# A change to a kernel

A Trainium2 kernel in raw Bass. Each change is traced through the code before it is run; then its result is given, and at the end why.

## The inputs

From the reference program:

~~~python
D_MODEL = 1024
BATCH = 1
SEQ = 256
DEPTH = 2
HEAD_DIM = 64
NA_HEADS = 8
DIFF_HEADS = 4
GQA_Q_HEADS = 8
GQA_KV_HEADS = 2
BRANCH_WIDTH = 512
N_BRANCHES = 3
D_FF = 2816
GRID_W = 64
NA_WIN_ROWS = 8
NA_WIN_COLS = 16
WINDOW = 128
BLOCK = 128
T5_BUCKETS = 32
T5_MAX_DIST = 128
T5_HEADS = DIFF_HEADS + GQA_Q_HEADS
NEG_INF = -1e30
EPS = 1e-6
PROJ_SPLITS = (
    NA_HEADS * HEAD_DIM, NA_HEADS * HEAD_DIM, NA_HEADS * HEAD_DIM,
    DIFF_HEADS * 2 * HEAD_DIM, DIFF_HEADS * 2 * HEAD_DIM, DIFF_HEADS * 2 * HEAD_DIM,
    GQA_Q_HEADS * HEAD_DIM, GQA_KV_HEADS * HEAD_DIM, GQA_KV_HEADS * HEAD_DIM,
)
W_IN_COLS = sum(PROJ_SPLITS)
PROJ_OFFSETS = tuple(sum(PROJ_SPLITS[:i + 1]) for i in range(len(PROJ_SPLITS) - 1))
CHUNK = 64
N_MEM = 256
N_A_LAYERS = DEPTH // 2
N_B_LAYERS = DEPTH - N_A_LAYERS
MAIN_WIDTH = 3 * D_MODEL // 4
MEM_WIDTH = D_MODEL // 4
MIX_WIDTH = MAIN_WIDTH + MEM_WIDTH
HG_HEAD_DIM = 128
HG_HEADS = MAIN_WIDTH // HG_HEAD_DIM
MEM_HEADS = 4
def setup_inputs(seed=0):
    out = dict(first_inputs(seed))
    for name, value in second_inputs(seed + 1).items():
        if name != "x":
            out[name + "_2"] = value
    return out
def setup_inputs(seed=0):
    import zlib
    import numpy as np
    out = dict(_drawn_inputs(seed))
    spreads = {}
    factors = {'b_gate': 8.0,
     'na_rpb': 3.627,
     'diff_subln_g': 3.693,
     'gqa_sink': 8.0,
     'ffn1_norm_2': 4.724,
     'mix_norm_2': 3.891,
     'mem_norm_2': 8.0,
     'mem_q_gain_2': 8.0,
     'mem_k_gain_2': 8.0,
     'hgrn_o_gain_2': 5.566,
     'fox_q_gain_2': 25.037,
     'kv_norm_2': 8.0,
     'fox_f_bias_2': 5.952,
     'fox_k_gain_2': 21.96,
     'ffn2_norm_2': 5.561}
    for name, (base, spread) in spreads.items():
        noise = np.random.default_rng([zlib.crc32(name.encode()), seed]).standard_normal(out[name].shape)
        drawn = base * np.exp(spread * noise) if base else spread * noise
        out[name] = __import__('jax').numpy.asarray(drawn.astype(out[name].dtype))
    for name, factor in factors.items():
        out[name] = (out[name] * factor).astype(out[name].dtype)
    return out
~~~

## The kernel

This version passes the check below. Parts that the changes do not touch are left out, as marked.

~~~python
import math
from contextlib import ExitStack
import numpy as np
import concourse.bass as bass
from concourse import mybir
F32 = mybir.dt.float32
F32R = mybir.dt.float32r
ALU = mybir.AluOpType
ACT = mybir.ActivationFunctionType
AX_X = mybir.AxisListType.X
P = 128
D_MODEL = 1024
SEQ = 256
# ... lines 14 to 17 left out
TT = SEQ // P
HD = 64
EPS = 1e-6
SCALE = HD ** -0.5
# ... lines 22 to 25 left out
AHEAD = 2
FFN_SLOTS = FT + FT // 2
C_ID, C_BLK, C_PRE, C_ONE, C_NAM, C_SEG, C_LEFT, C_HM, C_CAUS, C_HOT, C_GM, C_END = np.cumsum(
    [0, P, P, P, P, GRID_W, 7 * P, P, 7 * HD, TT * SEQ, 512, 512]).tolist()
R_NORM, R_FINAL, R_FFN1, R_MIX, R_MEM, R_KV, R_FFN2 = 0, 48, 56, 72, 88, 104, 112
R_BG, R_LB, R_HG, R_SUB, R_MQ, R_MK, R_FQ, R_FK, R_FB, R_BOTH, R_EPS = 0, 48, 54, 55, 57, 59, 61, 62, 63, 64, 72
def constants():
# ... lines 33 to 45 left out
    c[:, C_HM + 6 * HD:C_HM + 7 * HD] = np.tile(np.eye(HD), (2, 1))
# ... lines 47 to 76 left out
        self.fill = [0] * 8
        self.o = 0
        self.link = 0
    def use(self, bank):
        self.fill[bank] += 1
        return self.fill[bank]
# ... lines 83 to 91 left out
def mixed_transformer(nc, A, C, out):
# ... lines 93 to 115 left out
    MIX_STEPS = [6, 8, 9, 11, 12, 13, 15, 16, 18, 19, 21, 22, 24, 25, 26]
    V_SLOTS = {4: 0, 5: 2, 10: 4, 11: 6, 14: 8}
    MEM_UNITS = [("mem", j, j * P) for j in range(2)]
    FOX_UNITS = [("mem", j) for j in range(2)] + [("fox", j) for j in range(6)]
# ... lines 120 to 151 left out
    with ExitStack() as ctx:
# ... lines 153 to 162 left out
        sq = sb("sq", [P, KT, SEQ])
# ... lines 164 to 169 left out
        epsc = sb("epsc", [P, 1])
        memk = sb("memk", [P, DEPTH, 2, SEQ])
        memv = sb("memv", [P, DEPTH, TT, 2 * P])
        negm = sb("negm", [P, 2, 2, TT])
        ssum = sb("ssum", [P, 2, 2, TT])
# ... lines 175 to 181 left out
        qn = sb("qn", [P, 2, SEQ])
# ... lines 183 to 192 left out
        K = 1024
# ... lines 194 to 240 left out
        Lf = at("Lf", 30 * K, [P, 2, 2, TT, SEQ])
# ... lines 242 to 246 left out
        fln = at("fln", 44 * K, [P, TT, P])
# ... lines 248 to 250 left out
        ps = ctx.enter_context(nc.psum_tensor("ps", [P, 8, 512], F32))
# ... lines 252 to 269 left out
        filled = [sem(f"filled{i}") for i in range(8)]
        drained = [sem(f"drained{i}") for i in range(8)]
        l_ready, p_exp, p_ready = sem("l_ready"), sem("p_exp"), sem("p_ready")
        y_hi, y_lo = sem("y_hi"), sem("y_lo")
        qn_sq, qn_rs, qn_done = sem("qn_sq"), sem("qn_rs"), sem("qn_done")
# ... lines 275 to 372 left out
        def _(pool):
            n = Place()
            nc.gpsimd.memset(rows[:, :, :], 0.0).then_inc(zeroed, 1)
            nc.gpsimd.memset(epsc[:, :], EPS).then_inc(zeroed, 1)
# ... lines 377 to 384 left out
            pool.dma_start(lamp[:, :, :, :], bass.AP(lam.tensor, 0, [[0, P], [4 * HD, DEPTH], [HD, 4], [1, HD]])).then_inc(vec_in, 16)
# ... lines 386 to 396 left out
            for kind, *arg in PLAN:
                if kind == "mix":
                    l = arg[0]
                    s = 24 * l
                    for u, (what, j, _) in enumerate(MIX_UNITS):
                        for c in range(1 if what == "diff" else 2):
                            r = n_bias % 4
                            if n_bias >= 4:
                                pool.wait_ge(l_ready, freed[n_bias - 4])
# ... lines 406 to 433 left out
        def _(pe):
# ... lines 435 to 502 left out
            def slot(g, gr, e, er, rhs, nts=(0, 1), hooks=None, waits=None):
# ... lines 504 to 541 left out
            def qk_norm(src=qn, b=7):
                n.q += 1
                pe.wait_ge(qn_sq, n.q)
                fill(b)
                mm(ps[:, b, :], blk, src[:, :, :].rearrange("p a n -> p (a n)"), start=True, stop=True).then_inc(filled[b], 1)
            def unit_steps(units, L, PT, queries, keys, values, ready):
                turned = {}
                u0 = n.u
# ... lines 550 to 575 left out
                def turn(u, c):
                    if 0 <= u < len(units) and not (c and units[u][0] == "diff"):
                        if c == 0:
                            pe.wait_ge(p_ready, u0 + u + 1)
# ... lines 580 to 588 left out
            for kind, *arg in PLAN:
# ... lines 590 to 637 left out
                elif kind == "ffn":
# ... lines 639 to 656 left out
                    def gate_totals():
# ... lines 658 to 662 left out
                        mm(ps[:, 5, 12:24], pre, fln[:, 1, f12], start=False, stop=True).then_inc(filled[5], 1)
# ... lines 664 to 728 left out
                elif kind == "mix":
# ... lines 730 to 736 left out
                    for s in range(27):
                        step = MIX_STEPS.index(s) if s in MIX_STEPS else None
# ... lines 739 to 837 left out
                elif kind == "hgrn":
                    e0 = n.e
                    def head(what, hh, t):
                        if what == "turn":
                            pe.wait_ge(summed, e0 + 3 * (hh // 2) + 3)
                            pe.wait_ge(lf_done, hh // 2 + 1)
# ... lines 844 to 858 left out
                        elif what == "scores":
                            pe.wait_ge(hx_ready, 2 * hh + t + 1)
# ... lines 861 to 872 left out
                        elif what == "sums":
                            pe.wait_ge(hs_ready, hh + 1)
# ... lines 875 to 900 left out
                    for s in range(2, 13):
                        if s == 2:
                            qk_norm()
                        hooks = {2 * p + 1: (lambda p=p: turn_at(s, p)) for p in range(3)}
# ... lines 905 to 909 left out
                elif kind == "kv":
                    e0 = n.e
                    duo(n.g, n.e, hkv, h_in, 6)
                    for s in range(2, 7):
                        def between():
# ... lines 915 to 917 left out
                            if s in (3, 5):
                                qk_norm(qn if s == 3 else sq[:, 6:8, :])
                        slot(n.g + s, n.g + s, n.e + s, n.e + s, hkv, nts=(1,) if s == 6 else (0, 1), hooks={3: between})
                    n.g += 7
                    n.e += 7
                elif kind == "fox":
                    q0 = n.q
                    turned_fill, av_fill = {}, {}
                    def scores(u):
                        if not 0 <= u < len(FOX_UNITS):
                            return
                        what, j = FOX_UNITS[u]
                        pe.wait_ge(qn_done, q0 + u // 2 + 1)
                        queries, keys = (fqm[:, j, :], memk[:, 1, j, :]) if what == "mem" else (fq[:, j, :], fk[:, j, :])
                        for c in range(2):
                            rows_ = slice(HD * c, HD * c + HD)
                            fill(4 + c)
                            mm(ps[:, 4 + c, 0:SEQ], queries[rows_, P:], keys[rows_, :], start=True, stop=True)
                            m = SEQ if what == "mem" else P
                            mm(ps[:, 4 + c, SEQ:SEQ + m], queries[rows_, 0:P], keys[rows_, 0:m], start=True, stop=True)\
                                .then_inc(filled[4 + c], 1)
                    def turned(u):
                        if not 0 <= u < len(FOX_UNITS):
                            return
                        pe.wait_ge(p_ready, u0 + u + 1)
                        blocks = [(0, 1), (0, 0), (1, 1), (1, 0)] if FOX_UNITS[u][0] == "mem" else [(0, 1), (0, 0), (1, 0)]
                        for c in range(2):
                            fill(6 + c)
                            for i, (t, a) in enumerate(blocks):
                                last = nc.tensor.transpose(ps[:, 6 + c, i * P:(i + 1) * P], Lf[:, u % 2, c, a, t * P:(t + 1) * P], ident)
                            last.then_inc(filled[6 + c], 1)
                        turned_fill[u] = n.fill[6], n.fill[7]
                    def values(u):
                        if not 0 <= u < len(FOX_UNITS):
                            return
                        what, j = FOX_UNITS[u]
# ... lines 954 to 957 left out
                        v_ = memv[:, 1] if what == "mem" else fv
                        for c in range(2):
                            o = ps[HD * c:HD * c + HD, 2, 0:SEQ]
                            col = slice(j * P + HD * c, j * P + HD * c + HD)
                            pt = PTf[:, u % 2, c].rearrange("p t q -> p (t q)")
                            mm(o, v_[:, 0, col], pt[:, 0:SEQ], start=True, stop=False, skip_group_check=True)
                            m = 0 if what == "mem" else P
                            last = mm(o[:, m:], v_[:, 1, col], pt[:, SEQ:2 * SEQ - m], start=False, stop=True, skip_group_check=True)
                        last.then_inc(filled[2], 1)
                    u0 = n.u
                    narrow_duo(n.g, h, h_in, 6)
                    for s in range(2, 7):
                        i = 2 * (s - 3)
                        def norm_of(s_):
                            if s_ == 2:
                                pe.wait_ge(summed, n.e + 2)
                                qk_norm(qn, 3)
                            elif s_ in (3, 4):
                                qk_norm(qn if s_ == 3 else sq[:, 6:8, :], 3)
                        def third():
                            turned(i - 1)
                            norm_of(s)
# ... lines 980 to 986 stand in the diff
                    n.g += 7
                    n.e += 7
                    n.u += 8
                elif kind == "store":
# ... lines 991 to 998 left out
        def _(act_e):
# ... lines 1000 to 1002 left out
            def load_log():
                nc.scalar.preload_act_table_set("natural_log")
            def split(g, gr):
                if isinstance(g, int) and g >= TOTAL:
                    return
                act_e.wait_ge(raw_in[gr % RING], 4 * g + (16 - 4 * (gr % RING)))
                if not isinstance(g, int) or g >= RING:
                    act_e.wait_ge(slot_done, g - (RING - 1))
                fn(whi[:, gr % RING, :], raw[:, gr % RING, :], ACT.Copy).then_inc(hi_done, 1)
            stats_due = []
            def mean_log():
                n.use(4)
                act_e.wait_ge(filled[4], n.fill[4])
                if stats_due and stats_due[0] == "both":
                    fn(rstd[:, :], ps[:, 4, 0:SEQ], ACT.Ln, bias=gain(1, R_EPS), scale=1.0 / D_MODEL)
                    fn(rstdf[:, :], ps[:, 4, SEQ:], ACT.Ln, bias=epsc[:, 0:1], scale=1.0 / D_MODEL).then_inc(drained[4], 1)
                else:
                    fn(rstd[:, :], ps[:, 4, 0:SEQ], ACT.Ln, bias=epsc[:, 0:1], scale=1.0 / D_MODEL).then_inc(drained[4], 1)
            def mean_root():
                act_e.wait_ge(drained[4], n.fill[4])
                fn(rstd[:, :], rstd[:, :], ACT.Exp, scale=-0.5).then_inc(rstd_ready, 1)
                if stats_due.pop() == "both":
                    fn(rstdf[:, :], rstdf[:, :], ACT.Exp, scale=-0.5).then_inc(final_rstd, 1)
            def norm_pair(j, row, x=None, src=xT, dst=h):
                act_e.wait_ge(x_ready, (n.x if x is None else x) + j + 1)
                for k in (2 * j, 2 * j + 1):
                    last = fn(dst[:, k, 0:SEQ], src[:, k, :], ACT.Copy, scale=gain(0, row + k))
                last.then_inc(h_hi, 1)
            def squares(j, x=None):
                act_e.wait_ge(x_ready, (n.x if x is None else x) + j + 1)
                fn(sq[:, 2 * j:2 * j + 2, :], xT[:, 2 * j:2 * j + 2, :], ACT.Square).then_inc(sq_ready, 1)
            def copy_out(g, c, e, er, only=None):
# ... lines 1035 to 1040 left out
                if only is not None:
# ... lines 1042 to 1046 left out
            def rsqrt(dst, srcs, width, drains, done):
                load_log()
                for b, (d, src) in zip(drains, srcs):
                    act_e.wait_ge(filled[b], n.fill[b])
                    fn(d, src, ACT.Ln, bias=epsc[:, 0:1], scale=1.0 / width).then_inc(drained[b], 1)
                for b in drains:
                    act_e.wait_ge(drained[b], n.fill[b])
                fn(dst, dst, ACT.Exp, scale=-0.5).then_inc(done, 1)
            def qk_norm(src, ready):
                qk_squares(src, ready)
                qk_roots()
# ... lines 1058 to 1063 left out
            def qk_roots(dst=qn, b=7):
                n.use(b)
                flat = dst[:, :, :].rearrange("p a n -> p (a n)")
                rsqrt(flat, [(flat, ps[:, b, :])], HD, [b], qn_rs)
            def rows_out(dst, src, b=6, scale=1.0):
                n.use(b)
                act_e.wait_ge(filled[b], n.fill[b])
                fn(dst, src, ACT.Copy, scale=scale).then_inc(drained[b], 1)
            def unit_steps(units, L, PT, y, ytile):
                s0 = n.s
                def mid(k):
                    if k < len(units):
                        n.use(4)
                        n.use(5)
                        for c in range(2):
                            act_e.wait_ge(l_ready, s0 + 2 * k + c + 1)
                            if units[k][0] == "gqa":
                                fn(esnk[:, k % 2, c, :], esnk[:, k % 2, c, :], ACT.Exp)
                            for a in range(TT):
                                last = fn(L[:, k % 2, c, a, :], L[:, k % 2, c, a, :], ACT.Exp, bias=negm[:, k % 2, c, a:a + 1],
                                          accum_out=ssum[:, k % 2, c, a:a + 1])
                        last.then_inc(p_exp, 1)
# ... lines 1086 to 1104 left out
            for kind, *arg in PLAN:
                if kind == "start":
                    def token_sums(i):
                        act_e.wait_ge(nat_in[i], 16)
                        for t in range(TT):
                            fn(junk[:, :], natl[:, i, t, :], ACT.Square, accum_out=ssq[:, 2 * i + t:2 * i + t + 1]).then_inc(ssq_done, 1)
# ... lines 1111 to 1120 left out
                    fn(ssq[:, :], ssq[:, :], ACT.Ln, bias=epsc[:, 0:1], scale=1.0 / D_MODEL).then_inc(ssq_done, 1)
                    act_e.wait_ge(ssq_done, 5)
                    fn(ssq[:, :], ssq[:, :], ACT.Exp, scale=-0.5).then_inc(ssq_done, 1)
# ... lines 1124 to 1149 left out
                elif kind == "stats":
                    load_log()
# ... lines 1152 to 1159 left out
                elif kind == "ffn":
# ... lines 1161 to 1169 left out
                    def pair(i, j):
# ... lines 1171 to 1176 left out
                        split(g + 2 + AHEAD, gr + 2 + AHEAD)
                        act_e.wait_ge(prod_ready, q0 + i + 1)
                        fn(act[:, bass.ds(2 * i, 2), 0:SEQ], accT[:, (c + 1) % 2], ACT.Copy).then_inc(act_hi, 1)
                        if not isinstance(i, int) or i < FT // 2 - 1:
                            copy_out(g + 2, c, e + 2, er)
                            split(g + 3 + AHEAD, gr + 3 + AHEAD)
                    split(n.g + AHEAD, n.g + AHEAD)
                    copy_out(n.g, n.c, n.e, n.e)
                    split(n.g + 1 + AHEAD, n.g + 1 + AHEAD)
                    ring_loop(act_e, FT // 2, pair, peel=0 if q0 else 2)
                    if n.f == 0:
                        rows_out(memv[:, 1].rearrange("p t n -> p (t n)"), ps[:, 6, :])
                        load_log()
                        for l, b in enumerate((7, 5)):
                            n.use(b)
                            act_e.wait_ge(filled[b], n.fill[b])
                            fn(qm[:, l].rearrange("p a n -> p (a n)"), ps[:, b, :], ACT.Ln, bias=epsc[:, 0:1], scale=1.0 / HD)\
# ... lines 1194 to 1196 left out
                        fn(qm[:, :], qm[:, :], ACT.Exp, scale=-0.5).then_inc(mk_rs, 1)
                        act_e.wait_ge(lb_ready, 1)
                        for l in range(DEPTH):
                            fn(lamw[:, l, 2:4], lamw[:, l, 0:2], ACT.Exp)
                        fn(lbc[:, 1, :], lbc[:, 0, :], ACT.Exp).then_inc(small_exp, 1)
                    if arg[0] == 6:
                        act_e.wait_ge(fz_ready, 1)
                        fn(fz[:, 1, :], fz[:, 0, :], ACT.Abs).then_inc(fz_log, 1)
                        act_e.wait_ge(fz_log, 1)
                        fn(fz[:, 1, :], fz[:, 1, :], ACT.Exp, scale=-1.0).then_inc(fz_log, 1)
                        act_e.wait_ge(fz_log, 2)
# ... lines 1208 to 1214 stand in the diff
                    n.f += 1
                    if arg[0] == 4:
                        n.x += 4
# ... lines 1218 to 1228 stand in the diff
                                for j in pair:
                                    norm_pair(j, arg[1], dst=hkv if arg[0] == 5 else h)
                            if arg[0] != 7:
                                for j in pair:
                                    squares(j)
# ... lines 1234 to 1236 left out
                elif kind == "mix":
                    l = arg[0]
                    mid, end = unit_steps(MIX_UNITS, Lmix, PTmix, ymix, lambda k: k)
                    def gate(s):
                        if s >= 15:
                            t = accT[:, (n.c + s) % 2]
                            act_e.wait_ge(acc_free, n.e + s + 1)
                            for i in range(2):
                                last = fn(t[:, i, :], t[:, i, :], ACT.Tanh, scale=0.5,
                                          bias=gain(1, R_BG + 24 * l + 2 * (s - 15) + i))
# ... lines 1247 to 1249 left out
                    for s in range(27):
                        split(n.g + s + AHEAD, n.g + s + AHEAD)
                        gate(s - 1)
                        if s - 1 in V_SLOTS:
                            v = V_SLOTS[s - 1]
                            m = P if s == 15 else 2 * P
                            rows_out(vnat[:, :, v * P:v * P + m], ps[:, 6, 0:TT * m].rearrange("p (t n) -> p t n", t=TT))
# ... lines 1257 to 1269 left out
                elif kind == "branch":
                    Lw = Lmix[:, 0].rearrange("p c a n -> p (c a n)")
                    for s in range(6):
                        split(n.g + s + AHEAD, n.g + s + AHEAD)
# ... lines 1274 to 1285 left out
                            fn(mrg[:, j:j + 4, 0:SEQ], gates[:, 8 + j:12 + j, :], ACT.Copy).then_inc(h_hi, 2)
                    n.g += 6
                    n.e += 6
                    n.h += 1
                elif kind == "out":
# ... lines 1291 to 1298 stand in the diff
                                split(n.g + 2, n.g + 2)
                                split(n.g + 3, n.g + 3)
                            copy_out(n.g + s, n.c + s, n.e + s, n.e + s)
                            guard[(n.c + s) % 2] = (x_ready, n.x + s + 1)
                        if s == 2:
# ... lines 1304 to 1313 left out
                elif kind == "hgrn":
                    def head(what, hh, t):
                        if what == "turn":
                            rows_out(hnat[:, hh % 2].rearrange("p a n -> p (a n)"), ps[:, 2, :], 2)
                        elif what == "decay":
                            for b in range(2):
                                n.use(4 + b)
                                act_e.wait_ge(filled[4 + b], n.fill[4 + b])
                                fn(hD[:, t, 4 * b:4 * b + 4, :].rearrange("p a n -> p (a n)"), ps[:, 4 + b, :],
                                   ACT.Exp).then_inc(drained[4 + b], 1)
# ... lines 1324 to 1327 left out
                        elif what == "sums":
                            n.use(3)
                            act_e.wait_ge(filled[3], n.fill[3])
                            root = hroot if hh // 2 == 1 else sq[:, 6:8, :]
                            if hh == 4:
                                act_e.wait_ge(hn_mul, 1)
                            fn(sq[:, hh, :], ps[:, 3, P:3 * P], ACT.Copy)
                            fn(root[:, hh % 2, :], ps[:, 3, P:3 * P], ACT.Square).then_inc(drained[3], 1)
                        else:
                            root = hroot if hh == 1 else sq[:, 6:8, :]
# ... lines 1338 to 1353 left out
                    for s in range(13):
                        split(n.g + s + AHEAD, n.g + s + AHEAD)
# ... lines 1356 to 1368 left out
                        elif s:
                            load_log()
                            act_e.wait_ge(f_gate, hp + 1)
                            fn(hlf[:, hp % 2], hlf[:, hp % 2], ACT.Ln).then_inc(lf_done, 1)
                        turn_at(s, 3)
                        if s == 1:
                            qk_roots()
# ... lines 1376 to 1384 left out
                elif kind == "kv":
                    for s in range(7):
                        split(n.g + s + AHEAD, n.g + s + AHEAD)
                        if s == 4:
                            qk_roots()
                        if s in (4, 5):
                            v = 2 * P * (s - 4)
                            rows_out(fv[:, :, v:v + 2 * P], ps[:, 6, :].rearrange("p (t n) -> p t n", t=TT))
                        if s == 6:
                            qk_roots(sq[:, 6:8, :])
# ... lines 1395 to 1405 left out
                    n.e += 7
                    n.c += 7
                elif kind == "fox":
                    s0 = n.s
# ... lines 1410 to 1427 stand in the diff
                        m = 2 * SEQ if FOX_UNITS[u][0] == "mem" else SEQ + P
                        for c in range(2):
                            rows_out(PTf[:, u % 2, c].rearrange("p t q -> p (t q)")[:, 0:m], ps[:, 6 + c, 0:m], 6 + c)
                    def upper_out(u):
                        if not 0 <= u < len(FOX_UNITS):
                            return
                        what, j = FOX_UNITS[u]
                        n.use(2)
                        if what == "mem":
                            act_e.wait_ge(filled[2], n.fill[2])
                            fn(yf[:, 6 + j, 0:SEQ], ps[:, 2, 0:SEQ], ACT.Copy).then_inc(y_hi, 1)
                        else:
                            act_e.wait_ge(drained[2], n.fill[2])
                            fn(yf[:, j, 0:SEQ], sq[:, j, :], ACT.Copy).then_inc(y_hi, 1)
                    def step(i):
                        exps(i)
# ... lines 1444 to 1469 stand in the diff
                            fn(t, t, ACT.Tanh, scale=0.5).then_inc(z_post, 1)
                            n.post += 1
                    guard[:] = [None, None]
                    n.g += 7
# ... lines 1474 to 1484 left out
        def _(dve):
            n = Place()
            v = nc.vector
            def link(ins):
                n.link += 1
                ins.then_inc(dve_link, 1)
                dve.wait_ge(dve_link, n.link)
            def split(g, gr):
                if isinstance(g, int) and g >= TOTAL:
                    return
                dve.wait_ge(hi_done, g + 1)
                v.tensor_tensor(wlo[:, gr % RING, :], raw[:, gr % RING, :], whi[:, gr % RING, :].bitcast(F32), ALU.subtract)\
                    .then_inc(lo_done, 1)
            def acc(er):
                return ps[:, 2 * (er % 2):2 * (er % 2) + 2, 0:SEQ]
            def add_up(dst, c, e, er, cr=None, scaled=True, root=None):
                dve.wait_ge(acc_copied, c + 1)
                v.tensor_tensor(dst, acc(er), accT[:, (c if cr is None else cr) % 2], ALU.add).then_inc(summed, 1)
# ... lines 1503 to 1505 left out
                if root is None:
                    dve.wait_ge(rstd_ready, n.n)
                v.tensor_tensor(dst, dst, rstd2 if root is None else root, ALU.mult).then_inc(acc_free, 1)
# ... lines 1509 to 1515 left out
            def sum_squares(j, weighted=False):
                n.squares += 1
                dve.wait_ge(sq_ready, n.squares)
                if weighted:
                    for i in range(2):
# ... lines 1521 to 1523 left out
                        else:
                            ins = v.scalar_tensor_tensor(sqw[:, i, :], sq[:, k, :], gain(1, R_BOTH + k), sqw[:, i, :], ALU.mult, ALU.add)
                    link(ins)
# ... lines 1527 to 1532 left out
            def qk_norm(dst, g_col, src=qn, b=7):
                n.q += 1
                n.use(b)
                dve.wait_ge(qn_rs, n.q)
                v.scalar_tensor_tensor(dst, dst, g_col, src[:, :, :], ALU.mult, ALU.mult).then_inc(qn_done, 1)
# ... lines 1538 to 1540 left out
            def unit_steps(units, L, y, ytile, layer=0):
                u0, s0 = n.u, n.s
                turned = {}
                def mid(k):
                    if 0 <= k - 3 < len(units) and units[k - 3][0] != "diff":
                        lower_part(k - 3)
                    if k < len(units):
                        kind, j, _ = units[k]
                        for c in range(2):
# ... lines 1550 to 1559 left out
                            else:
# ... lines 1561 to 1570 left out
                                ins = v.scalar_tensor_tensor(L[:, k % 2, c], src.rearrange("p (a n) -> p a n", a=TT), SCALE,
# ... lines 1572 to 1582 left out
                            ins.then_inc(l_ready, 1)
                def end(k):
# ... lines 1585 to 1589 left out
                    if k < len(units):
                        kind = units[k][0]
                        dve.wait_ge(p_exp, u0 + k + 1)
# ... lines 1593 to 1601 left out
                        if kind == "diff":
                            link(ins)
                            for a in range(TT):
                                ins = v.scalar_tensor_tensor(L[:, k % 2, 0, a, :], L[:, k % 2, 1, a, :], r[:, 1, a:a + 1],
# ... lines 1606 to 1646 left out
            for kind, *arg in PLAN:
                if kind == "start":
# ... lines 1649 to 1674 left out
                    v.memset(ssum[:, 0, 0, :], 0.0).then_inc(drained[3], 1)
# ... lines 1676 to 1691 left out
                    v.memset(ssum[:, 0, 1, :], 0.0).then_inc(drained[5], 1)
# ... lines 1693 to 1715 left out
                elif kind == "ffn":
# ... lines 1717 to 1744 left out
                    def gate_rows(heads):
                        for hh in heads:
# ... lines 1747 to 1749 left out
                            for a in range(TT):
                                ins = v.scalar_tensor_tensor(fb[:, hh, a, :], ps[:, b, 0:SEQ], fdn[:, 1 - a, hh:hh + 1], caus[:, a, :],
# ... lines 1752 to 1757 left out
                    for s in range(FT // 2):
# ... lines 1759 to 1769 left out
                        if arg[0] == 4 and 1 <= s <= 4:
                            dve.wait_ge(final_rstd, 1)
                            for k in (2 * s - 2, 2 * s - 1):
                                ins = v.scalar_tensor_tensor(xT[:, k, :], xT[:, k, :], gain(0, R_FINAL + k), rstdf[:, :],
# ... lines 1774 to 1797 left out
                elif kind == "mix":
# ... lines 1799 to 1806 left out
                    for s in range(27):
# ... lines 1808 to 1822 left out
                        elif s == 14:
# ... lines 1824 to 1826 left out
                            for g_ in range(2):
                                src = slice(HD * g_, HD * g_ + HD)
                                for half in range(2):
                                    v.tensor_tensor(kdup[HD * half:HD * half + HD, g_, :], ps[src, b, 0:SEQ],
# ... lines 1831 to 1846 left out
                elif kind == "branch":
                    Lw = Lmix[:, 0].rearrange("p c a n -> p (c a n)")
                    d4 = sq[:, 4:8, :].rearrange("p a n -> p (a n)")
                    for s in range(6):
                        split(n.g + s + AHEAD, n.g + s + AHEAD)
# ... lines 1852 to 1870 left out
                        v.memset(ssum[:, 0, 0, :], 0.0).then_inc(acc_free, 1)
                        if s >= 2:
                            dve.wait_ge(summed, n.e + s + 1)
                            g0_ = gates[:, j:j + 4, :]
                            if i == 2:
                                link(v.tensor_tensor(g0_, g0_, gt, ALU.add))
# ... lines 1877 to 1882 left out
                    n.e += 6
                    n.h += 1
                elif kind == "out":
                    if arg[0] == 3:
                        gates_of(2)
# ... lines 1888 to 1896 stand in the diff
                        if arg[0] == 3:
                            dve.wait_ge(slot_done, n.g + s + 1)
                            src = ps[:, FOX_OUT_BANKS[s], :].rearrange("p (a n) -> p a n", a=2)
                            v.tensor_tensor(x2, x2, src, ALU.add).then_inc(x_ready, 1)
                            if s:
                                dve.wait_ge(summed, e)
                            v.memset(ssum[:, 0, 0, :], 0.0).then_inc(summed, 1)
                        else:
# ... lines 1905 to 1910 left out
                            v.memset(ssum[:, 0, 0, :], 0.0).then_inc(acc_free, 1)
# ... lines 1912 to 1918 left out
                    if arg[0] == 3:
                        dve.wait_ge(summed, n.e + 4)
                        v.memset(ssum[:, 0, 0, :], 0.0).then_inc(acc_free, 11)
# ... lines 1922 to 1926 left out
                elif kind == "hgrn":
                    def head(what, hh, t):
                        if what == "turn":
                            n.use(2)
                        elif what == "decay":
# ... lines 1932 to 1934 left out
                            if t == 0:
                                dve.wait_ge(z_post, n.post0 + 2 * (hh // 2) + 2)
                            kt = hk[:, hh, t * P:(t + 1) * P]
                            qt = hq[:, hh, t * P:(t + 1) * P]
                            over = lambda x, m: bass.AP(x.tensor, x.offset, [x.ap[0], [0, m], [1, P]])
                            m = 7 if t else 8
                            link(v.tensor_tensor(hxk[:, t, 0:m, :], hD[:, t, 0:m, :], over(kt, m), ALU.mult))
                            m = 8 if t else 7
                            v.tensor_tensor(hD[:, t, 0:m, :], hD[:, t, 0:m, :], over(qt, m), ALU.mult).then_inc(hx_ready, 1)
                        elif what == "scores":
# ... lines 1945 to 1947 left out
                            if hh and t == 0:
                                dve.wait_ge(filled[3], n.sums)
                            v.tensor_copy(hrect[0:HD, t, :], ps[0:HD, b, 7 * HD:])
                            v.tensor_tensor(hmul[:, :], ps[:, b, 0:7 * HD], hcst[:, 8 * P:], ALU.mult).then_inc(drained[b], 1)
# ... lines 1952 to 1958 left out
                            dve.wait_ge(hs_half, 2 * hh + t + 1)
# ... lines 1960 to 1993 left out
                    for s in range(13):
# ... lines 1995 to 2011 left out
                        if s and part == 0:
                            dve.wait_ge(z_post, n.post)
                            for i in range(2):
                                hh = 2 * hp + i
                                link(v.tensor_scalar(t[:, i, :], t[:, i, :], lbc[:, 3, hh:hh + 1], lbc[:, 2, hh:hh + 1],
# ... lines 2017 to 2019 left out
                        if s == 1:
                            qk_norm(hqm[:, :, :], gain(1, R_MQ))
# ... lines 2022 to 2027 left out
                    v.memset(ssum[:, 0, 0, :], 0.0).then_inc(acc_free, 13)
# ... lines 2029 to 2033 left out
                elif kind == "kv":
                    for s in range(7):
                        split(n.g + s + AHEAD, n.g + s + AHEAD)
                        if s == 4:
                            qk_norm(fk[:, 0:2, :], gain(1, R_FK))
                        elif s == 6:
                            qk_norm(fk[:, 2:4, :], gain(1, R_FK), sq[:, 6:8, :])
# ... lines 2041 to 2047 left out
                        else:
# ... lines 2049 to 2055 left out
                            link(v.tensor_scalar(fz[:, 2, :], fz[:, 0, :], 0.0, None, ALU.min))
# ... lines 2057 to 2061 left out
                elif kind == "fox":
                    u0, p0 = n.u, n.post
                    turned_fill = {}
                    def logits(u):
                        if not 0 <= u < len(FOX_UNITS):
                            return
                        what, j = FOX_UNITS[u]
                        for c in range(2):
                            b = 4 + c
                            n.use(b)
                            dve.wait_ge(filled[b], n.fill[b])
                            if c == 0 and u >= 2:
# ... lines 2074 to 2083 stand in the diff
                                ins = v.tensor_tensor_reduce(Lf[:, u % 2, c, a, 0:m], ps[:, b, a * SEQ:a * SEQ + m],
                                                             fb[:, 2 * j + c, a, 0:m], -SCALE, 3e38, ALU.add, ALU.min,
                                                             negm[:, u % 2, c, a:a + 1])
                            ins.then_inc(drained[b], 1)
# ... lines 2088 to 2094 stand in the diff
                            for a in range(TT):
                                m = P if a and FOX_UNITS[u][0] == "fox" else SEQ
                                pt = Lf[:, u % 2, c, a, 0:m]
                                ins = v.tensor_scalar(pt, pt, r[:, c, a:a + 1], None, ALU.mult)
                        ins.then_inc(p_ready, 1)
                        turned_fill[u] = n.use(6), n.use(7)
                    def gated(u):
                        if not 0 <= u < len(FOX_UNITS):
                            return
                        what, j = FOX_UNITS[u]
# ... lines 2105 to 2109 left out
                    def lower_part(u):
                        if not 0 <= u < len(FOX_UNITS):
                            return
                        what, j = FOX_UNITS[u]
                        n.y_hi += 1
                        dve.wait_ge(y_hi, n.y_hi)
                        yt = yf[:, 6 + j if what == "mem" else j, :]
                        src = ps[:, 2, 0:SEQ] if what == "mem" else sq[:, j, :]
                        v.tensor_tensor(yt[:, SEQ:], src, yt[:, 0:SEQ].bitcast(F32), ALU.subtract)\
                            .then_inc(drained[2] if what == "mem" else y_lo, 1)
# ... lines 2120 to 2149 stand in the diff
                    n.s += 4
                    n.u += 8
                elif kind == "store":
                    for b in (0, 2):
                        n.use(4 + b)
# ... lines 2155 to 2182 left out
~~~

## The check

Each version is built for the chip and then run in the instruction-level simulator with its race detector on. The run must end, and the outputs must be finite and agree with the reference within bounds. A version can fail by a data race, a semaphore race, a deadlock, NaN or inf, wrong values, a read of memory that it has not written, or a refusal by the build. The simulator fills memory that was never written with NaN and refuses most reads of bytes that still belong to an earlier tile.

## Change 1, to the kernel above

~~~diff
--- before.py
+++ after.py
@@ -980,7 +980,7 @@
                         hooks = {1: lambda: scores(i), 2: lambda: values(i - 2), 3: third,
                                  5: lambda: scores(i + 1), 6: lambda: values(i - 1)}
                         if s == 2:
-                            hooks = {3: third, 5: lambda: qk_norm(sq[:, 6:8, :])}
+                            hooks = {2: third, 3: lambda: qk_norm(sq[:, 6:8, :])}
                         narrow_slot(n.g + s, n.e + s, s, h, hooks)
                         if s > 2:
                             turned(i)
@@ -1208,7 +1208,11 @@
                         load_log()
                         fn(fz[:, 1, :], fz[:, 1, :], ACT.Ln, bias=one[:, 0:1]).then_inc(fz_log, 1)
                         rows_out(fv[:, :, 4 * P:6 * P], ps[:, 6, :].rearrange("p (t n) -> p t n", t=TT))
+                        rows_out(fln[:, :, :].rearrange("p t n -> p (t n)"), ps[:, 6, 0:SEQ], scale=-1.0 / SCALE)
                         qk_roots()
+                        n.use(5)
+                        for hh in range(12):
+                            n.use(4 + hh % 4)
                     n.g += FT
                     n.e += FT
                     n.c += FT
@@ -1218,11 +1222,6 @@
                     for s in range(FT // 2):
                         if s:
                             split(n.g + s + AHEAD, n.g + s + AHEAD)
-                        if arg[0] == 6 and s == 1:
-                            rows_out(fln[:, :, :].rearrange("p t n -> p (t n)"), ps[:, 6, 0:SEQ], scale=-1.0 / SCALE)
-                            n.use(5)
-                            for hh in range(12):
-                                n.use(4 + hh % 4)
                         if s in (5, 10):
                             pair = (s // 5 * 2 - 2, s // 5 * 2 - 1)
                             if arg[1] is not None:
@@ -1291,8 +1290,8 @@
                     if arg[0] == 3:
                         turned(7)
                         upper_out(6)
+                        upper_out(7)
                         split(n.g + 3, n.g + 3)
-                        upper_out(7)
                     for s in range(4):
                         if arg[0] < 3:
                             if s == 0:
@@ -1410,18 +1409,22 @@
                     def exps(u):
                         if not 0 <= u < len(FOX_UNITS):
                             return
-                        mem = FOX_UNITS[u][0] == "mem"
                         for c in range(2):
                             n.use(4 + c)
-                            if mem:
+                            if FOX_UNITS[u][0] == "mem":
                                 act_e.wait_ge(l_ready, s0 + 2 * u + c + 1)
+                                for a in range(TT):
+                                    last = fn(Lf[:, u % 2, c, a, :], ps[:, 4 + c, a * SEQ:(a + 1) * SEQ], ACT.Exp, scale=SCALE,
+                                              bias=negm[:, u % 2, c, a:a + 1], accum_out=ssum[:, u % 2, c, a:a + 1])
+                                last.then_inc(drained[4 + c], 1)
                             else:
                                 act_e.wait_ge(drained[4 + c], n.fill[4 + c])
-                            for a in range(TT):
-                                m = P if a and not mem else SEQ
-                                last = fn(Lf[:, u % 2, c, a, 0:m], Lf[:, u % 2, c, a, 0:m], ACT.Exp, bias=negm[:, u % 2, c, a:a + 1],
-                                          scale=1.0 if mem else -1.0, accum_out=ssum[:, u % 2, c, a:a + 1])
-                        last.then_inc(p_exp, 1)
+                                for a in range(TT):
+                                    m = P if a else SEQ
+                                    last = fn(Lf[:, u % 2, c, a, 0:m], Lf[:, u % 2, c, a, 0:m], ACT.Exp, scale=-1.0,
+                                              bias=negm[:, u % 2, c, a:a + 1], accum_out=ssum[:, u % 2, c, a:a + 1])
+                                if c:
+                                    last.then_inc(p_exp, 1)
                     def turned(u):
                         if not 0 <= u < len(FOX_UNITS):
                             return
@@ -1444,26 +1447,35 @@
                         turned(i - 1)
                         upper_out(i - 2)
                     for s in range(7):
-                        split(n.g + s + AHEAD, n.g + s + AHEAD)
                         if s == 0:
+                            split(n.g + 2, n.g + 2)
                             mean_log()
                             mean_root()
                             qk_squares(fqm[:, :, :], (summed, n.e + 1), free=1)
                         elif s == 1:
                             qk_squares(fq[:, 0:2, :], (summed, n.e + 2), sq[:, 6:8, :], 1)
+                            split(n.g + 3, n.g + 3)
                         elif s == 2:
-                            qk_roots(qn, 3)
-                            qk_roots(sq[:, 6:8, :])
+                            load_log()
+                            for d, b in ((qn, 3), (sq[:, 6:8, :], 7)):
+                                act_e.wait_ge(filled[b], n.use(b))
+                                fn(d[:, :, :].rearrange("p a n -> p (a n)"), ps[:, b, :], ACT.Ln, bias=epsc[:, 0:1],
+                                   scale=1.0 / HD).then_inc(drained[b], 1)
+                            for d, b in ((qn, 3), (sq[:, 6:8, :], 7)):
+                                act_e.wait_ge(drained[b], n.fill[b])
+                                fn(d[:, :, :], d[:, :, :], ACT.Exp, scale=-0.5).then_inc(qn_rs, 1)
+                            split(n.g + 4, n.g + 4)
                             qk_squares(fq[:, 2:4, :], (summed, n.e + 3), free=1)
                         else:
                             step(2 * s - 6)
                             if s < 5:
                                 qk_roots((qn, sq[:, 6:8, :])[s - 3], 3)
+                            if s == 6:
+                                split(n.g + 8, n.g + 8)
                             step(2 * s - 5)
+                            split(n.g + (9 if s == 6 else s + 2), n.g + (9 if s == 6 else s + 2))
                         if s == 3:
                             qk_squares(fq[:, 4:6, :], (summed, n.e + 4), sq[:, 6:8, :], 1)
-                        if s == 6:
-                            split(n.g + 9, n.g + 9)
                         if s >= 4:
                             act_e.wait_ge(summed, n.e + s + 1)
                             t = accT[:, s % 2]
@@ -1888,9 +1900,10 @@
                         lower_part(5)
                         gated(6)
                         lower_part(6)
-                        split(n.g + 3, n.g + 3)
                         gated(7)
                         lower_part(7)
+                        split(n.g + 2, n.g + 2)
+                        split(n.g + 3, n.g + 3)
                     for s in range(4):
                         c, e = n.c + s, n.e + s
                         x2 = xT[:, 2 * s:2 * s + 2, :]
@@ -2074,10 +2087,9 @@
                                 for b2, f2 in zip((6, 7), turned_fill[u - 2]):
                                     dve.wait_ge(filled[b2], f2)
                             if what == "mem":
-                                v.tensor_scalar(Lf[:, u % 2, c].rearrange("p a n -> p (a n)"), ps[:, b, :], SCALE, None, ALU.mult)\
-                                    .then_inc(drained[b], 1)
-                                dve.wait_ge(drained[b], n.fill[b])
-                                v.tensor_reduce(negm[:, u % 2, c, :], Lf[:, u % 2, c], AX_X, ALU.max, negate=True).then_inc(l_ready, 1)
+                                m = negm[:, u % 2, c, :]
+                                link(v.tensor_reduce(m, ps[:, b, :].rearrange("p (a n) -> p a n", a=TT), AX_X, ALU.max, negate=True))
+                                v.tensor_scalar(m, m, SCALE, None, ALU.mult).then_inc(l_ready, 1)
                                 continue
                             for a in range(TT):
                                 m = P if a else SEQ
@@ -2088,7 +2100,11 @@
                     def scaled(u):
                         if not 0 <= u < len(FOX_UNITS):
                             return
-                        dve.wait_ge(p_exp, u0 + u + 1)
+                        if FOX_UNITS[u][0] == "mem":
+                            for b in (4, 5):
+                                dve.wait_ge(drained[b], n.fill[b])
+                        else:
+                            dve.wait_ge(p_exp, u0 + u - 1)
                         r = rinv[:, u % 2]
                         link(v.reciprocal(r, ssum[:, u % 2]))
                         for c in range(2):
@@ -2120,30 +2136,31 @@
                     def gates_of(p):
                         dve.wait_ge(z_post, p0 + p + 1)
                         v.tensor_scalar(fg[:, 2 * p:2 * p + 2, :], accT[:, p % 2], 0.5, 0.5, ALU.mult, ALU.add).then_inc(gate_done, 1)
-                    def step(i):
+                    def step(i, g=None):
                         lower_part(i - 3)
                         logits(i)
+                        if g is not None:
+                            split(g, g)
                         gated(i - 2)
                         scaled(i)
                     for s in range(7):
-                        split(n.g + s + AHEAD, n.g + s + AHEAD)
+                        if s < 2:
+                            split(n.g + s + AHEAD, n.g + s + AHEAD)
                         if s == 2:
                             qk_norm(fqm[:, :, :], gain(1, R_MQ + 1), qn, 3)
                             qk_norm(fq[:, 0:2, :], gain(1, R_FQ), sq[:, 6:8, :])
                         if s >= 3:
                             if s >= 5:
                                 gates_of(s - 5)
-                            step(2 * s - 6)
+                            step(2 * s - 6, n.g + s + 1)
+                            step(2 * s - 5, n.g + 8 if s == 6 else None)
                             if s < 5:
                                 qk_norm(fq[:, 2 * s - 4:2 * s - 2, :], gain(1, R_FQ), (qn, sq[:, 6:8, :])[s - 3], 3)
-                            step(2 * s - 5)
                         dst = fqm[:, :, :] if s == 0 else fq[:, 2 * s - 2:2 * s, :] if s < 4 else accT[:, s % 2]
                         src = ps[:, 2 * s:2 * s + 2, 0:SEQ] if s < 2 else ps[:, s % 2, :].rearrange("p (a n) -> p a n", a=2)
                         dve.wait_ge(slot_done, n.g + s + 1)
                         dve.wait_ge(rstd_ready, n.n)
                         v.tensor_tensor(dst, src, rstd2, ALU.mult).then_inc(summed, 1)
-                        if s == 6:
-                            split(n.g + 9, n.g + 9)
                     n.post += 3
                     n.g += 7
                     n.e += 7
~~~

### Trace

1. Hunks in order.
   - PE fox, s == 2: hooks move from positions 3 and 5 to 2 and 3 (banks 3, 7).
   - ACT, ffn 6: the `fln` copy out of bank 6 and 13 `n.use` counts move from the next loop's s == 1 to the end of the block.
   - ACT out, arg 3: `upper_out(7)` goes before `split(n.g + 3, ...)`.
   - ACT fox `exps`: mem units read PSUM banks 4 and 5 directly, increment `drained`, and no longer increment `p_exp`.
   - ACT fox loop: the splits are spread out and the s == 2 roots are interleaved.
   - DVE out: two splits (n.g+2, n.g+3) after `lower_part(7)`.
   - DVE `logits`: the max is taken from PSUM and then scaled into `negm`.
   - DVE `scaled`: new waits.
   - DVE fox loop: splits past s = 1 move into `step`, and the qk_norm goes after the second step.

2. PE hooks. `third` at s == 2 runs `turned(-3)`, which returns, then `pe.wait_ge(summed, n.e + 2)` and `qk_norm(qn, 3)`. The wait covers the DVE read of banks 2 and 3 in s == 1. Then `qk_norm(sq[:, 6:8, :])` fills bank 7. The `qn_sq` order, qn then sq, matches ACT's squares order at s == 0 and s == 1. Position 2 only asks for `summed` n.e+2 earlier, so the question becomes whether DVE's s == 1 can finish; step 6 takes that up.

3. `fln` copy. Bank 6 is read by `rows_out` through `n.use(6)` and `filled[6]`, directly after the `fv` copy from the same bank. The counts keep their order for bank 6. Does `qk_roots` on bank 7 standing between disturb bank 5? Banks count separately in `fill`, so no. The PE lines that fill bank 6 a second time are left out, so what follows on PE cannot be checked further.

4. Mem path. `logits(u)` does `link(v.tensor_reduce(m, ps[:, b, :]...` and then scales `m` by SCALE, incrementing `l_ready`. exp(SCALE·x − SCALE·max) equals the former value. VectorE may take one PSUM input, and ScalarE may read PSUM. Can ACT and DVE collide on bank 4? ACT waits `l_ready`, which follows the linked reduce, so the reduce is complete. PE refills after `drained[4 + c]`, now incremented after ACT's last read; ScalarE is a strict FIFO, and the second `fn` carries the increment. Each use of a bank still gives one increment. The `Lf` slot written for u is 0 and 1, both mem units; slot reuse from u = 2 is guarded by `filled[b2]` of the transposes.

5. `scaled`: for mem it waits `drained[4]` and `drained[5]` at `n.fill`, just set by `logits(u)`, so ssum and Lf are both complete. For fox it waits `p_exp` at u0+u−1: u = 2 gives u0+1, the first increment; u = 7 gives u0+6, the sixth. ACT increments at c == 1 only, so the counts agree. This closes.

6. Split order in the fox loop. ACT:
   - s == 0: `split(n.g + 2, n.g + 2)`, mean_log, mean_root, `qk_squares(fqm[:, :, :], (summed, n.e + 1), free=1)`.
   - s == 1: `qk_squares(fq[:, 0:2, :], (summed, n.e + 2), sq[:, 6:8, :], 1)` and only then `split(n.g + 3, n.g + 3)`.
   
   DVE:
   - s == 0: `split(n.g + 2)`, then the product into `fqm`, with `.then_inc(summed, 1)` reaching n.e+1.
   - s == 1: `if s < 2: split(n.g + s + AHEAD, ...)`, that is g = n.g+3, then the product into `fq[:, 0:2, :]`, reaching n.e+2.
   
   DVE's split begins `dve.wait_ge(hi_done, g + 1)`, so here it needs `hi_done` at n.g+4. Each ACT split adds one to `hi_done`; the removed line at s == 0 was also `split(n.g + 2)`, so after the new s == 0 the count is n.g+3. Who supplies the fourth? Only ACT's `split(n.g + 3)`.

7. Can ACT reach that split? It stands behind the squares of `fq[:, 0:2, :]`. The body of `qk_squares` is left out, but its argument names `(summed, n.e + 2)`, and its source is precisely what DVE writes at s == 1 (`fq[:, 2 * s - 2:2 * s, :]`). PE's own `pe.wait_ge(summed, n.e + 2)` and ACT's later `act_e.wait_ge(summed, n.e + s + 1)` confirm the numbering: slot s ends at n.e+s+1. So ACT waits for n.e+2, which DVE gives after its split, which waits for ACT's split. That is a ring of two.

8. Is there an escape? The early return `g >= TOTAL` does not apply: `out` follows and splits its own n.g+3, a higher number, and slot s == 3 itself multiplies these weights. Could the queues overtake? The Trainium skill's PSUM page states that ScalarE and VectorE queues are strict FIFO, and a wait placed on the engine's stream holds what follows. Before the change ACT split n.g+3 at the top of s == 1, ahead of the squares, and the ring was open. PE cannot break it: at slot 2 it waits for the same `summed` n.e+2. The ring therefore stands.

9. Remaining places, briefly.
   - ACT splits n.g+2 through n.g+9 each occur once, and n.g+10 in out.
   - DVE: n.g+2 and n.g+3, then `step` gives +4, +5, +6, +7 and +8, then out gives +9 and +10. Every number occurs once.
   - DVE's qk_norm after step 2s−5 is still ahead of `scores(4)`, which needs `qn_done` q0+3.
   - Roots at s == 2 keep drained-before-Exp, and `n.use(b)` returns the count.
   
   None of these is met before the ring.

10. Weighing: the arithmetic of the mem path holds, and the split numbering is complete. The order of ACT's s == 1 pair against DVE's s == 1 split is a cyclic wait on every schedule, met at the second fox slot before any changed softmax line runs. The forecast is a hang.

Verdict before the run: it deadlocks (chance of passing: 5 in 100).

### Result

The version deadlocked.

~~~text
DeadlockException: Deadlock detected!
simulate(): machine quiescent with 6 timeline(s) still parked — deadlock:
  Core 0: DVE waits for ACT, ACT waits for DVE.
  The program has branches, so an instruction said to be still to come may never run.
  Core 0: DVE is stuck at I-17978 (TensorTensor, kernel.py:1508): hi_done (Sem104) is 336 and must be >= 337. ACT I-14456 (Activation, kernel.py:1011) would add 1, but comes 3 instructions after I-14452, where ACT is stuck; 24 more instructions would add to it.
  Core 0: ACT is stuck at I-14452 (EventSemaphore, just before kernel.py:1062): summed (Sem108) is 257 and must be >= 258. DVE I-17981 (TensorTensor, kernel.py:2163) would add 1, but comes 2 instructions after I-17978, where DVE is stuck; 15 more instructions would add to it.
  Core 0: PE is stuck at I-10572 (EventSemaphore, just before kernel.py:546): summed (Sem108) is 257 and must be >= 258. DVE I-17981 (TensorTensor, kernel.py:2163) would add 1, but comes 2 instructions after I-17978, where DVE is stuck; 15 more instructions would add to it.
  Core 0: SP is stuck at I-785 (DMACopy, kernel.py:345): slot_done (Sem106) is 335 and must be >= 336. PE I-10606 (Matmult, kernel.py:480) would add 1, but comes 33 instructions after I-10572, where PE is stuck; 25 more instructions would add to it.
  Core 0: PL is stuck at I-18406 (EventSemaphore, just after kernel.py:431): barrier_Pool_Activation_PE_DVE_SP_gather (Sem96) is 0 and must be >= 4. SP I-18403 (Drain, just after kernel.py:370) would add 1, but comes 35 instructions after I-785, where SP is stuck; 3 more instructions would add to it.
~~~

## Trying a fix

Steps 6 and 7 of the trace found this ring: DVE waits for hi_done 337, ACT for summed 258 at line 1062. ACT's `split(n.g + 3, n.g + 3)` must precede its s == 1 squares; moving DVE's split behind its product instead would hold PE's slot 3 longer.

~~~diff
--- before.py
+++ after.py
@@ -1454,6 +1454,6 @@
                             qk_squares(fqm[:, :, :], (summed, n.e + 1), free=1)
                         elif s == 1:
+                            split(n.g + 3, n.g + 3)
                             qk_squares(fq[:, 0:2, :], (summed, n.e + 2), sq[:, 6:8, :], 1)
-                            split(n.g + 3, n.g + 3)
                         elif s == 2:
                             load_log()
~~~

ACT now gives hi_done n.g+4 before it needs summed n.e+2, so DVE's split and product can finish. The later pairs hold: ACT supplies n.g+4 at s == 2, then n.g+5 to n.g+9, each ahead of DVE's matching split without needing a later DVE result. No count changes. What remains is a race or a wait in left-out lines, in the direct PSUM path or out's PE order, which the hang hid. Chance of passing: 86 in 100.

The patched version passed the check.

The run confirms that the ring was the only fault the check met; the patched version was not run on a chip. The patch cures it and gives up one piece of the change, the squares ahead of the split at ACT's s == 1. "would hold PE's slot 3 longer" is not shown: slot 3 follows slot 2, whose hook already waits for DVE's s == 1 product. No hunk was tested alone.

## Why change 1 failed

At s == 1 ACT's increment of `hi_done` stood behind its wait for `summed`, and DVE gives that `summed` only after a split that waits for the same `hi_done`; this follows from the code's order and the message. Before the change ACT split at the top of every trip, before the squares, and that kept the ring open. A chip (not run) would hang too: the Trainium skill's page on debugging hangs lists an unsatisfiable set of semaphore waits as a cause.

The trace in hindsight. Steps 6 and 7 decided it, and both hold. Step 7 rested on the left-out body of `qk_squares`; the message, which parks ACT on `summed`, settles it. Step 8's claim that PE waits for the same value is confirmed as well. Step 9's last sentence is too wide: of the splits that it lists, n.g+2 runs on both engines at s == 0, before the ring. Step 3 left the PE lines that fill bank 6 unseen; the patched version keeps the moved `fln` copy and passed. No second fault showed.

To carry over. When a change moves a producing step behind a wait on one engine, list for each loop trip what the consuming engine waits for before it gives the awaited increment, and follow those waits through any other engine that they lead to. Do this with the real semaphore counts.
